# A change to a kernel

A Trainium2 kernel in raw Bass. Each change is traced through the code before it is run; then its result is given, and at the end why.

## The inputs

From the reference program:

~~~python
D_MODEL = 1024
BATCH = 1
SEQ = 256
DEPTH = 2
GRID_W = 64
CTX_LEN = 256
N_MIXERS = 3
N_LAYERS_A = (DEPTH + 2) // N_MIXERS
N_LAYERS_B = (DEPTH + 1) // N_MIXERS
N_LAYERS_C = DEPTH // N_MIXERS
N_MOD = 6
HEAD_DIM = 64
N_HEADS = D_MODEL // (2 * HEAD_DIM)
V_HEAD_DIM = 2 * HEAD_DIM
Q_BLOCK = 128
ROPE_THETA = 10000.0
D_FF = 4 * D_MODEL
HYENA_EMB_DIM = 33
HYENA_FILTER_ORDER = 64
HYENA_SHORT_WIDTH = 3
HYENA_DECAY_TARGET = 1e-2
HYENA_FAST_DECAY_PCT = 0.3
HYENA_SLOW_DECAY_PCT = 1.5
CONV_WIDTH = 31
NORM_EPS = 1e-6
LN_EPS = 1e-5
DEPTH_2 = 1
MIX = D_MODEL // 2
GM_CHUNK = 128
GM_GROUPS = 4
GM_GW = MIX // GM_GROUPS
CONV_WIDTH_2 = 4
LRU_BLOCKS = 8
LRU_BW = MIX // LRU_BLOCKS
LRU_C = 8.0
N_HEADS_2 = 8
HEAD_DIM_2 = MIX // N_HEADS_2
N_KV = 2
HPG = N_HEADS_2 // N_KV
CMP_LEN = 32
CMP_STRIDE = 16
SLC_LEN = 64
SLC_TOPN = 8
WIN = 512
NSA_Q = N_HEADS_2 * HEAD_DIM_2
NSA_KV = N_KV * HEAD_DIM_2
POOL_WINDOWS = (2, 4, 8, 16)
POOL_GROUPS = len(POOL_WINDOWS)
EPS = 1e-6
def setup_inputs(seed=0):
    out = dict(first_inputs(seed))
    for name, value in second_inputs(seed + 1).items():
        if name != "x":
            out[name + "_2"] = value
    return out
def setup_inputs(seed=0):
    import zlib
    import numpy as np
    out = dict(_drawn_inputs(seed))
    spreads = {}
    factors = {'hy_b_short': 2.827,
     'hy_b_out': 29.431,
     'gm_norm_g_2': 32.541,
     'gm_b_2': 27.744,
     'lru_ba_2': 64.0,
     'lru_bx_2': 51.35,
     'cmp_pe_2': 59.614,
     'pool_scale_2': 22.033,
     'router_b_group_2': 56.104,
     'router_b_expert_2': 42.949,
     'final_norm_g_2': 8.366,
     'attn_subln': 3.244,
     'hy_b_in': 4.776,
     'conv_b_2': 6.045,
     'lru_wa_2': 3.603,
     'norm2_g_2': 8.0}
    for name, (base, spread) in spreads.items():
        noise = np.random.default_rng([zlib.crc32(name.encode()), seed]).standard_normal(out[name].shape)
        drawn = base * np.exp(spread * noise) if base else spread * noise
        out[name] = jnp.asarray(drawn.astype(out[name].dtype))
    for name, factor in factors.items():
        out[name] = (out[name] * factor).astype(out[name].dtype)
    return out
~~~

## The kernel

This version passes the check below. Parts that the changes do not touch are left out, as marked.

~~~python
from contextlib import ExitStack
import math
import numpy as np
import concourse.bass as bass
from concourse import mybir
F32 = mybir.dt.float32
F32R = mybir.dt.float32r
ACT = mybir.ActivationFunctionType
ALU = mybir.AluOpType
AX = mybir.AxisListType.X
P = 128
D = 1024
KT = D // P
T = 256
TT = T // P
DFF = 4096
HEADS = 8
RING = 3
CW = 2048
EXPERTS = 16
DE = 512
MIX = 512
MT = MIX // P
NCMP = 15
CMP_STRIDE, CMP_LEN = 16, 32
HD = 64
LAM_INIT = 0.8 - 0.6 * math.exp(0.0)
SCALE = HD ** -0.5
# ... lines 29 to 31 left out
POOL_WINDOWS = (2, 4, 8, 16)
# ... lines 33 to 61 left out
    gate = lambda e: [mat("moe_w_gate_2", (0, e), 256 * j) for j in range(2)]
# ... lines 63 to 68 left out
    after = {w: 1 for w in range(12)}
# ... lines 70 to 77 left out
        for _ in range(after.get(w, 0)):
# ... lines 79 to 83 left out
STREAM, AT, MODS = weight_stream()
N_CHUNKS = len(STREAM)
I_QKV, I_AO, I_MLP0, I_HY, I_HO, I_MLP1, I_PROJ, I_BR, I_WO, I_MOE = (AT[w] for w in (0, 12, 16, 48, 60, 64, 96, 112, 136, 140))
# ... lines 87 to 120 left out
NCONST_B = _at
# ... lines 122 to 132 left out
    first = (p % 32) < 16
# ... lines 134 to 136 left out
    inv = (f(10000.0) ** (-(np.arange(16, dtype=f)) / f(16))).astype(f)
# ... lines 138 to 147 left out
    for qt in range(2):
# ... lines 149 to 151 left out
    rec = np.stack([1.0 / np.minimum(t + 1, w) for w in POOL_WINDOWS]).astype(f)
# ... lines 153 to 169 left out
def program(nc, A, out, upto="all"):
# ... lines 171 to 177 left out
    def s(name):
        if name not in sems:
            sems[name] = stack.enter_context(nc.semaphore(name))
        return sems[name]
    def up(value, n=None, step=0):
        return value if n is None else n * step + value
# ... lines 184 to 196 left out
        before = 0
# ... lines 198 to 213 left out
    class Chain:
# ... lines 215 to 222 left out
        def enter(self, n, step):
            self.start, self.n, self.step = self.count, n, step
        def leave(self, turns):
            assert self.count == self.start + self.step, (self.count - self.start, self.step)
            self.count, self.n, self.step = self.start + self.step * turns, None, 0
    with stack:
        def alloc(where, name, shape, dt=F32):
            return where.enter_context(nc.sbuf_tensor(name, [P, *shape], dt))
        raw = alloc(stack, "raw", [RING, CW])
        macc = alloc(stack, "macc", [RING, 256])
        whi = alloc(stack, "whi", [RING, CW], F32R)
        wlo = alloc(stack, "wlo", [RING, CW], F32R)
# ... lines 235 to 238 left out
        sq = alloc(stack, "sq", [KT, T])
# ... lines 240 to 248 left out
        hdn = alloc(stack, "hdn", [T])
        ps = stack.enter_context(nc.psum_tensor("ps", [P, 8, 512], F32))
# ... lines 251 to 282 left out
        with ExitStack() as st:
            gm = alloc(st, "gm", [2, MT, T])
            gate = alloc(st, "gate", [MT, T])
            rec = alloc(st, "rec", [MT, T + 3])
            qn = alloc(st, "qn", [MT, T])
# ... lines 288 to 293 stand in the diff
            w1c = alloc(st, "w1c", [2, CMP_LEN * HD])
            w2c = alloc(st, "w2c", [2, HD])
            conb = alloc(st, "conb", [NCONST_B])
# ... lines 297 to 307 stand in the diff
        with ExitStack() as st:
            comb = alloc(st, "comb", [EXPERTS, T])
            sg = alloc(st, "sg", [DE // P, T])
            hmid = alloc(st, "hmid", [DE // P, T])
            ehi = alloc(st, "ehi", [DE // P, T], F32R)
            elo = alloc(st, "elo", [DE // P, T], F32R)
            wr = alloc(st, "wr", [KT, 20])
# ... lines 315 to 322 left out
        def pcol(name, a=0, k=None):
            c0, n = PCOL[name]
            return par[:, c0 + a:c0 + (a + k if k else n)]
# ... lines 326 to 328 left out
        ones, ident, rot = ccol("ones"), ccol("ident"), ccol("rot")
        def over_tiles(x, n):
            return x.unsqueeze(1).to_broadcast([P, n, x.shape[1]])
        def over_cols(x, w):
            return x.unsqueeze(2).to_broadcast([P, x.shape[1], w])
        def f32(x):
            return x.bitcast(F32)
        def mod_scale(layer, part, who):
            return modv[:, layer * 48 + part * 8:layer * 48 + part * 8 + 8, who]
        lamv = std[:]
        zfeat, fw1, fw2 = y[:, 0, :], y[:, 1, 0:HD], y[:, 1, HD:3 * HD].rearrange("p (a d) -> p a d", a=2)
# ... lines 340 to 359 stand in the diff
            W = A["weights"]
            for dst, src in [(cvec[:], A["cvec"]), (con[:], A["const"]), (par[:], A["params"]),
                             (lamv, A["attn_lambda"].partition_broadcast(P))]:
                sp.dma_start(dst, src).then_inc(s("small_loaded"), 16)
            sp.dma_start(h[:], A["x"]).then_inc(s("x_loaded"), 16)
            for j in range(4):
                if j == 2:
                    sp.dma_start(ctx[:], A["ctx"]).then_inc(s("ctx_loaded"), 16)
                sp.dma_start(mstart[:, 2 * j:2 * j + 2, :], A["mod_start"][:, 2 * j:2 * j + 2, :]).then_inc(s(f"start_loaded{j}"), 16)
# ... lines 369 to 383 left out
        @block.gpsimd
        def _(pool):
            if on("hyena"):
                pool.wait_ge(s("chunk_used"), I_HY)
                for dst, src in [(fwo[0:HD, :], A["hy_filt_w_out"]), (dft[:], A["dft"]), (idft[:], A["idft"])]:
# ... lines 389 to 396 stand in the diff
                for b in (lruw[:], rec[:, :, 0:3], xd[:, :, 0:16]):
                    ins = nc.gpsimd.memset(b, 0.0)
                ins.then_inc(s("lru_clear"), 1)
                pool.wait_ge(s("lru_clear"), 1)
                for w, name in enumerate(("lru_wa", "lru_wx")):
                    for o in range(2):
                        pool.dma_start(lruw[o * HD:(o + 1) * HD, w, :, o * HD:(o + 1) * HD], A[name][o]).then_inc(s("lru_loaded"), 16)
            if on("all"):
                pool.wait_ge(s("chunk_used"), I_MOE)
                for dst, src in [(wr[:], A["router_w"]), (rb[:], A["router_b"].partition_broadcast(P)), (order4[:], A["order4"])]:
                    pool.dma_start(dst, src).then_inc(s("router_loaded"), 16)
        @block.tensor
        def _(pe):
            mm = nc.tensor.matmul
            def three(o, w0, w1, x0, x1, first, last, **kw):
                mm(o, w0, x0, start=first, stop=False, **kw)
                mm(o, w1, x0, start=False, stop=False, **kw)
                return mm(o, w0, x1, start=False, stop=last, **kw)
            def three_rows(mm, o, a0, a1, w0, w1, first, last):
                mm(o, a0, w0, start=first, stop=False)
                mm(o, a0, w1, start=False, stop=False)
                return mm(o, a1, w0, start=False, stop=last)
            def weights_ready(i, n=None, step=0):
# ... lines 420 to 426 stand in the diff
                    for x_i, (x0, x1) in enumerate(xs):
                        o = bank_of(m, x_i)
                        for k in range(kts):
                            if x_wait and m == 0 and x_i == len(xs) - 1:
                                for c, part in cuts(x_wait, "lo"):
                                    if part.start == k:
                                        pe.wait_ge(*nth(x_wait, "lo", c + 1))
# ... lines 434 to 439 stand in the diff
                tt = 0
                for x0, x1 in xs:
                    for t0 in range(TT):
                        o = out_of(tt)
                        tt += 1
                        for k in range(KT):
# ... lines 446 to 451 left out
            def modulation(i, q, n=None, step=0, turn=0):
                pe.wait_ge(s("mod_drained"), up(q + 1, n, turn))
# ... lines 454 to 516 left out
            for i, g, q in items(I_QKV, I_ATT):
# ... lines 518 to 524 left out
                if g < 4:
                    ins = tiles(i, lambda m, x_i: ps[:, b + m, x_i * T:(x_i + 1) * T], [con_x, lat],
                                x_wait="x" if g == 0 else None)
# ... lines 528 to 536 left out
            def scores(u):
                hd, qt = divmod(u, 2)
# ... lines 539 to 581 left out
            def mlp(layer, tag, i0):
# ... lines 583 to 597 left out
                for i, g, q in items(*out_span(layer)):
# ... lines 599 to 607 left out
                    used(tiles(i, lambda m, _: ps[:, 2 * (m0 % 2) + m, 0:T], [(hid_hi, hid_lo)], k0=8 * kg,
                               first=kg == 0, last=kg == 3))
# ... lines 610 to 662 left out
            u_parts = (uhi, ulo)
# ... lines 664 to 682 left out
            def nsa_scores(u):
                j, g, qt = head(u)
# ... lines 685 to 691 left out
            def nsa_turn(u):
                j, g, qt = head(u)
# ... lines 694 to 701 left out
            def nsa_values(u):
                j, g, qt = head(u)
# ... lines 704 to 712 left out
                mm(o, vc[0:NCMP, g * HD:(g + 1) * HD], cmp_t[:, qt * 8 + g * 4 + j, :], start=False, stop=True).then_inc(s("nsa_out"), 1)
            if on("mixer"):
                sum_squares("mix_in", 5)
                for g in range(16):
                    i = I_PROJ + g
                    if g >= 4:
                        pe.wait_ge(s("proj_drained"), g - 3)
# ... lines 720 to 722 left out
                    elif g == 5:
                        ins = by_token(i, lambda tt: ps[:, g % 4, tt * 256:tt * 256 + 24], [u_parts], 24)
                    else:
                        ins = tiles(i, lambda m, _: ps[:, g % 4, m * T:(m + 1) * T], [u_parts], x_wait="mix_in" if g == 0 else None)
                    used(ins)
                    if g == 2:
# ... lines 729 to 795 stand in the diff
            if on("all"):
                sum_squares("moe_in", 5)
                pe.wait_ge(*nth("moe_in", "lo", 4))
                pe.wait_ge(s("router_lo"), 1)
                for t0 in range(TT):
                    for k in range(KT):
# ... lines 802 to 845 left out
        def _(act):
            fn = nc.scalar.activation
            def split(i, n=None, step=0):
                if i >= n_chunks and n is None or i in MODS:
                    return
                sl = i % RING
                act.wait_ge(s(f"raw_loaded{sl}"), up(16 * (i // RING + 1), n, 16 * step // RING))
                if i >= RING:
                    act.wait_ge(s("chunk_used"), up(i - RING + 1, n, step))
                fn(whi[:, sl, :], raw[:, sl, :], ACT.Copy).then_inc(s("hi_ready"), 1)
            def product(i, n=None, step=0):
                act.wait_ge(s("chunk_used"), up(i + 1, n, step))
# ... lines 858 to 917 left out
            def exps(u):
# ... lines 919 to 921 left out
                for p in range(2):
                    ins = fn(ebuf[:, u % 2, p, :], ps[:, 2 * (u % 2) + p, :], ACT.Exp, scale=SCALE,
                             bias=small[:, 4 * (u % 2) + p:4 * (u % 2) + p + 1],
# ... lines 925 to 967 left out
            def relu_squared(tag, g, c, n=None, step=0):
# ... lines 969 to 972 left out
                dst = hid_hi[:, 2 * c:2 * c + 2, :] if n is None else hid_hi[:, bass.ds(n * (2 * step) + 2 * c, 2), :]
                fn(dst, r, ACT.Square).then_inc(s("mlp_hid_hi"), 1)
            def mlp(layer, tag, i0, prev):
# ... lines 976 to 978 left out
                slots, turns, rest, body, _ = mlp_plan(layer)
# ... lines 980 to 1018 left out
            if on("hyena"):
# ... lines 1020 to 1024 left out
                for g in range(12):
# ... lines 1026 to 1030 left out
                    first = (16, 8, 0)[g // 4] + 2 * (g % 4)
# ... lines 1032 to 1050 left out
            def halves(m):
                return m.rearrange("p (m t) -> p m t", m=2)
            def head(u):
                return u // 4, (u // 2) % 2, u % 2
            def part(name, b, src):
                act.wait_ge(s(name + "_ready"), 1)
                fn(yhi[:, b:b + MT, :], src, ACT.Copy).then_inc(s(name + "_hi"), 1)
            if on("mixer"):
# ... lines 1059 to 1063 left out
                for g in range(16):
# ... lines 1065 to 1070 left out
                        act.sem_inc(s("proj_drained"), 1)
# ... lines 1072 to 1083 left out
                    elif g in (10, 11):
                        fn(xd[:, a, 16:16 + T], halves(src), ACT.Copy).then_inc(s("proj_drained"), 1)
                    elif g in (12, 13):
                        fn(vg[:, :, (g - 12) * 256:(g - 12) * 256 + 256], halves(src), ACT.Gelu_apprx_tanh).then_inc(s("proj_drained"), 1)
                    else:
                        fn(ug[:, a, :], halves(src), ACT.Gelu_apprx_tanh).then_inc(s("proj_drained"), 1)
                    split(I_PROJ + g + RING)
                    if g == 3:
                        act.wait_ge(s("cmp_hidden"), 1)
                        fn(hidc[:, :, 0:NCMP], ps[:, 4, 0:32].rearrange("p (c n) -> p c n", c=2)[:, :, 0:NCMP], ACT.Gelu_apprx_tanh)\
                            .then_inc(s("cmp_gelu"), 1)
                    if g == 5:
                        act.wait_ge(s("cmp_out"), 1)
                        fn(kc[:, 0:NCMP], ps[:, 5, 0:NCMP], ACT.Copy)
                        fn(vc[0:NCMP, :].rearrange("p (g d) -> p g d", g=2), ps[0:NCMP, 6:8, 0:HD], ACT.Copy).then_inc(s("cmp_stored"), 1)
                act.wait_ge(s("proj_drained"), 16)
                for n in range(TT):
# ... lines 1101 to 1130 stand in the diff
                        if u >= 2:
                            act.wait_ge(s("nsa_turned"), u - 1)
                        for b in range(2):
                            w = 4 * (u % 2) + b
                            ins = fn(nsa_e[:, u % 2, b, 0:(qt + 1) * P], ps[:, u % 2, b * T:b * T + (qt + 1) * P], ACT.Exp, scale=SCALE,
                                     bias=sm[:, 8 + w:9 + w], accum_out=sm[:, 16 + w:17 + w])
                        ins.then_inc(s("nsa_exps"), 1)
                    if 2 <= u <= 17:
# ... lines 1139 to 1141 left out
                        if v >= 2:
                            act.wait_ge(s("nsa_out"), v - 1)
                        fn(nsa_t[:, 2 * (v % 2):2 * (v % 2) + n // 2, :].rearrange("p a c -> p (a c)"), ps[:, 2 + v % 2, 0:n * P], ACT.Copy)\
                            .then_inc(s("nsa_copied"), 1)
                    if u >= 7 and (u - 3) % 4 == 0 or u == 19:
# ... lines 1147 to 1162 stand in the diff
                    split(I_WO + g + RING)
            if on("all"):
                next_squares("moe_in", "mixed")
                root("moe_in", 5)
                act.wait_ge(s("router_loaded"), 48)
                fn(wrhi[:], wr[:], ACT.Copy).then_inc(s("router_hi"), 1)
                high("moe_in", y, uhi)
                act.wait_ge(s("group_shifted"), 1)
                fn(ro[:, 2], ro[:, 1], ACT.Exp).then_inc(s("group_exp"), 1)
                act.wait_ge(s("top_gap"), 1)
                fn(ro[:, 12, :, 0:1], ro[:, 11, :, 0:1], ACT.Exp).then_inc(s("top_exp"), 1)
                def silu(i, j, n=None):
# ... lines 1175 to 1177 left out
                    fn(sg[:, 2 * j:2 * j + 2, :], halves(ps[:, j, :]), ACT.Silu).then_inc(s("moe_silu"), 1)
# ... lines 1179 to 1210 left out
        def _(dve):
            tt, ts, stt = nc.vector.tensor_tensor, nc.vector.tensor_scalar, nc.vector.scalar_tensor_tensor
            chain = Chain(dve, "dve_chain")
            def split(i, n=None, step=0):
                if i >= n_chunks and n is None:
                    return
                sl = i % RING
                if i in MODS:
                    weigh(i, n, step)
                    return
                dve.wait_ge(s("hi_ready"), up(weights_up_to(i), n, weights_up_to(i + step) - weights_up_to(i)))
                tt(wlo[:, sl, :], raw[:, sl, :], f32(whi[:, sl, :]), ALU.subtract).then_inc(s("lo_ready"), 1)
# ... lines 1223 to 1234 left out
            def modulation(i, q, n=None, step=0, turn=0):
                dve.wait_ge(s("chunk_used"), up(i + 1, n, step))
                t0 = START_TILES + 2 * q
                dst = slice(t0, t0 + 2) if n is None else bass.ds(n * (2 * turn) + t0, 2)
                b0 = PCOL["b_mod"][0]
                bias = par[:, b0 + t0:b0 + t0 + 2] if n is None else par[:, bass.ds(n * (2 * turn) + (b0 + t0), 2)]
# ... lines 1241 to 1456 left out
            if on("hyena"):
# ... lines 1458 to 1471 left out
                for half in range(2):
# ... lines 1473 to 1475 left out
                    vc, vs, hc, hs = ps[:, c:c + 2, :], ps[:, d:d + 2, :], spec[:, 0:2, a], spec[:, 2:4, a]
# ... lines 1477 to 1498 left out
            def halves(m):
                return m.rearrange("p (m t) -> p m t", m=2)
            def head(u):
                return u // 4, (u // 2) % 2, u % 2
            def low_part(name, b, src):
                dve.wait_ge(s(name + "_hi"), 1)
                tt(ylo[:, b:b + MT, :], src, f32(yhi[:, b:b + MT, :]), ALU.subtract).then_inc(s(name + "_lo"), 1)
# ... lines 1506 to 1545 left out
            if on("mixer"):
# ... lines 1547 to 1554 left out
                for g in range(16):
# ... lines 1556 to 1559 left out
                    if g == 8:
                        dve.wait_ge(s("proj_drained"), 8)
                        dve.wait_ge(s("lru_clear"), 1)
                        dve.wait_ge(s("cmp_hidden"), 1)
# ... lines 1564 to 1566 left out
                    if 9 <= g <= 11:
# ... lines 1568 to 1571 left out
                        else:
                            ins.then_inc(s("rec_conved"), 1)
                    if g == 12:
                        dve.wait_ge(s("proj_drained"), 12)
                        trailing_sums()
                dve.wait_ge(s("v_std"), 1)
                chain(nc.vector.reciprocal(sm[:, 4:6], sm[:, 2:4]))
# ... lines 1579 to 1635 stand in the diff
                    w = 8 + 4 * (u % 2)
                    sc = ps[:, u % 2, :].rearrange("p (b k) -> p b k", b=2)
                    diag = sc[:, :, qt * P:(qt + 1) * P]
                    chain(tt(diag, diag, over_tiles(causal, 2), ALU.add))
                    chain(nc.vector.tensor_reduce(sm[:, w + 2:w + 4], sc[:, :, 0:(qt + 1) * P], AX, ALU.max))
                    ts(sm[:, w:w + 2], sm[:, w + 2:w + 4], -SCALE, None, ALU.mult).then_inc(s("nsa_max"), 1)
                def nsa_weights(u):
                    j, g, qt = head(u)
                    dve.wait_ge(s("nsa_exps"), u + 1)
                    w = 16 + 4 * (u % 2)
                    r = sm[:, w + 2:w + 4]
                    hh = g * 4 + j
                    chain(nc.vector.reciprocal(r, sm[:, w:w + 2]))
                    chain(tt(r, r, gates[:, qt, 3 * hh + 1:3 * hh + 3], ALU.mult))
                    for b in range(2):
# ... lines 1651 to 1658 stand in the diff
                        nsa_weights(u - 1)
                    if u >= 7 and (u - 3) % 4 == 0 or u == 19:
                        j = (u - 3) // 4 - 1
# ... lines 1662 to 1686 stand in the diff
                low("merged", y, uhi, ulo)
                for g in range(4):
                    dve.wait_ge(s("chunk_used"), I_WO + g + 1)
                    a = slice(2 * g, 2 * g + 2)
                    ins = tt(h[:, a, :], h[:, a, :], halves(ps[:, g, :]), ALU.add)
                    ins.then_inc(s("h"), 1)
                    split(I_WO + g + RING)
            if on("all"):
                prenorm("moe_in", h, y, pcol("norm2"))
                dve.wait_ge(s("router_hi"), 1)
                tt(wrlo[:], wr[:], f32(wrhi[:]), ALU.subtract).then_inc(s("router_lo"), 1)
# ... lines 1698 to 1787 left out
def laid_out(x):
# ... lines 1789 to 1791 left out
    for i, (name, lead, r0, rows, cols) in enumerate(STREAM):
# ... lines 1793 to 1799 left out
        width = CW // k
# ... lines 1801 to 1841 left out
~~~

## The check

Each version is built for the chip and then run in the instruction-level simulator with its race detector on. The run must end, and the outputs must be finite and agree with the reference within bounds. A version can fail by a data race, a semaphore race, a deadlock, NaN or inf, wrong values, a read of memory that it has not written, or a refusal by the build. The simulator fills memory that was never written with NaN and refuses most reads of bytes that still belong to an earlier tile.

## Change 1, to the kernel above

~~~diff
--- before.py
+++ after.py
@@ -288,6 +288,7 @@
             ksw = alloc(st, "ksw", [2, T])
             vsw = alloc(st, "vsw", [TT, 256])
             xd = alloc(st, "xd", [MT, T + 16])
+            gated = alloc(st, "gated", [KT, T])
             yhi = alloc(st, "yhi", [4 * MT, T], F32R)
             with ExitStack() as st2:
                 ylo = alloc(st2, "ylo", [4 * MT, T], F32R)
@@ -297,11 +298,8 @@
             gmw = alloc(st, "gmw", [MT, P])
             gmb = alloc(st, "gmb", [MT, P])
             lruw = alloc(st, "lruw", [2, MT, P])
-            poolw = alloc(st, "poolw", [MT, P])
-            cpe = alloc(st, "cpe", [2, CMP_LEN])
             hidc = alloc(st, "hidc", [2, 16])
             kc = alloc(st, "kc", [16])
-            vc = alloc(st, "vc", [P])
             gates = alloc(st, "gates", [TT, 24])
             lru = alloc(st, "lru", [12, MT])
             sm = alloc(st, "sm", [64])
@@ -340,20 +338,25 @@
         farg, frnd, fpar = y[:, 2, :], y[:, 3, :], y[:, 5, 0:4]
         decay = y[:].rearrange("p (t a) c -> p t (a c)", t=TT)
         tapf, tapb = sq[:, 0:4, :].rearrange("p (t a) c -> p t (a c)", t=TT), sq[:, 4:8, :].rearrange("p (t a) c -> p t (a c)", t=TT)
+        poolw = macc[:].rearrange("p a c -> p (a c)")[:, 0:MT * P].rearrange("p (m c) -> p m c", m=MT)
+        vc, cpe = hdn[:, 0:P], hdn[:, P:P + 2 * CMP_LEN].rearrange("p (c l) -> p c l", c=2)
         def bcol(name):
             c0, n = CONST_B[name]
             return conb[:, c0:c0 + n]
-        ug, vg, gated = gm[:, 0], gm[:, 1].rearrange("p (t a) c -> p t (a c)", t=TT), gm[:].rearrange("p a m t -> p (a m) t")
+        ug, vg = gm[:, 0], gm[:, 1].rearrange("p (t a) c -> p t (a c)", t=TT)
+        mixb = gm[:].rearrange("p a m t -> p (a m) t")
         causal, tril = bcol("causal"), bcol("tril")
         blocks = sq[:, 0:4, :].rearrange("p a c -> p (a c)")[:, 0:2 * CMP_LEN * NCMP].rearrange("p (c l n) -> p c l n", c=2, l=CMP_LEN)
         cmp_t = sq[0:NCMP].rearrange("p a c -> p (a c)").rearrange("p (u q) -> p u q", u=16)
         cmp_p = sq[:, 0, 0:2 * HEADS * NCMP].rearrange("p (t h n) -> p t h n", t=TT, h=HEADS)
-        nsa_e = y[:, 0:4, :].rearrange("p (a b) k -> p a b k", a=2)
-        nsa_t = y[:, 4:8, :]
+        nsa_e = mixb[:, 0:4, :].rearrange("p (a b) k -> p a b k", a=2)
+        nsa_t = mixb[:, 4:8, :]
         slot_of = {n: MT * b for b, n in enumerate(BRANCH_ORDER)}
         TAPS_BANK = {(0, 0): 2, (0, 1): 4, (1, 0): 4, (1, 1): 6}
         SPEC_BANK = {(0, 0): 6, (0, 1): 2, (1, 0): 6, (1, 1): 4}
         CONV_BANKS = ((2, 3, 4, 5), (6, 7, 0, 1))
+        MID = {t: (2 * (t - 9) if t < 15 else t - 3) for t in range(9, 22)}
+        END = {**{t: 2 * (t - 9) + 1 for t in range(9, 15)}, 21: 19}
         block = stack.enter_context(nc.Block())
         @block.sync
         def _(sp):
@@ -389,8 +392,8 @@
                     pool.dma_start(dst, src).then_inc(s("hyena_loaded"), 16)
             if on("mixer"):
                 pool.wait_ge(s("chunk_used"), I_PROJ)
-                for dst, src in [(cpe[:], A["cmp_pe"]), (conb[:], A["const_b"]), (gmw[:], A["gm_ws"]),
-                                 (gmb[:].rearrange("p a b -> p (a b)"), A["gm_b"].partition_broadcast(P)), (poolw[:], A["pool_w"])]:
+                for dst, src in [(cpe, A["cmp_pe"]), (conb[:], A["const_b"]), (gmw[:], A["gm_ws"]),
+                                 (gmb[:].rearrange("p a b -> p (a b)"), A["gm_b"].partition_broadcast(P)), (poolw, A["pool_w"])]:
                     pool.dma_start(dst, src).then_inc(s("mixer_loaded"), 16)
                 for dst, src in [(w1c[:], A["cmp_w1"]), (w2c[:], A["cmp_w2"])]:
                     pool.dma_start(dst, src).then_inc(s("cmp_loaded"), 16)
@@ -420,7 +423,7 @@
                 pe.wait_ge(s("lo_ready"), up(i + 1, n, step))
             def used(ins):
                 ins.then_inc(s("chunk_used"), 1)
-            def tiles(i, bank_of, xs, kts=8, width=2, cols=T, k0=0, first=True, last=True, x_wait=None):
+            def tiles(i, bank_of, xs, kts=8, width=2, cols=T, k0=0, first=True, last=True, x_wait=None, between=None):
                 sl = i % RING
                 span = P * width
                 for m in range(width):
@@ -434,6 +437,8 @@
                             w = k * span + m * P
                             ins = three(o, whi[:, sl, w:w + P], wlo[:, sl, w:w + P], x0[:, k0 + k, :], x1[:, k0 + k, :],
                                         first and k == 0, last and k == kts - 1)
+                    if between and m == width // 2 - 1:
+                        between()
                 return ins
             def by_token(i, out_of, xs, ncols=256):
                 sl = i % RING
@@ -729,67 +734,77 @@
                         compress()
                     if g == 4:
                         compress_out()
-                pe.wait_ge(s("v_normed"), 1)
-                pe.wait_ge(s("cmp_stored"), 1)
-                for n in range(TT):
-                    for g in range(MT):
-                        ins = mm(ps[:, 4 + g // 2, (g % 2) * T + n * P:(g % 2) * T + (n + 1) * P], vg[:, n, g * P:(g + 1) * P], gmw[:, g, :],
-                                 start=True, stop=True)
-                ins.then_inc(s("gm_mixed"), 1)
-                pe.wait_ge(s("pooled"), 1)
-                for g in range(MT):
-                    ins = mm(ps[:, 6 + g // 2, (g % 2) * T:(g % 2 + 1) * T], poolw[:, g, :], xd[:, g, 16:16 + T], start=True, stop=True)
-                ins.then_inc(s("pool_mapped"), 1)
-                pe.wait_ge(s("rec_conved"), 1)
-                pe.wait_ge(s("lru_loaded"), 16 * 4)
-                pe.wait_ge(s("proj_drained"), 16)
-                for w in range(2):
-                    for m in range(MT):
-                        ins = mm(ps[:, 2 * w + m // 2, (m % 2) * T:(m % 2 + 1) * T], lruw[:, w, m, :], sq[:, m, :], start=True, stop=True)
-                ins.then_inc(s("rec_gates"), 1)
-                pe.wait_ge(s("lru_done"), 1)
-                pe.wait_ge(s("pool_lo"), 1)
-                pe.wait_ge(s("gm_lo"), 1)
-                for qt in range(2):
-                    for g in range(2):
-                        a = slice(g * HD, (g + 1) * HD)
-                        for j in range(4):
-                            ins = mm(ps[:, 4 + 2 * qt + g, 16 * j:16 * j + NCMP], qn[a, j, qt * P:(qt + 1) * P], kc[a, 0:NCMP], start=True, stop=True)
-                ins.then_inc(s("cmp_scores"), 1)
-                pe.wait_ge(s("cmp_weights"), 1)
-                for u in range(16):
-                    ins = nc.tensor.transpose(ps[0:NCMP, u // 4, (u % 4) * P:(u % 4 + 1) * P], cmp_p[:, u // 8, u % 8, :], ident)
-                ins.then_inc(s("cmp_turned"), 1)
-                pe.wait_ge(s("cmp_t_ready"), 1)
-                for u in range(19):
+                def beside(t):
+                    if t == 0:
+                        pe.wait_ge(s("pooled"), 1)
+                        pe.wait_ge(s("cmp_stored"), 1)
+                        for g in range(MT):
+                            ins = mm(ps[:, 4 + g // 2, (g % 2) * T:(g % 2 + 1) * T], poolw[:, g, :], xd[:, g, 16:16 + T], start=True, stop=True)
+                        ins.then_inc(s("pool_mapped"), 1)
+                    if t == 1:
+                        pe.wait_ge(s("v_normed"), 1)
+                        pe.wait_ge(s("proj_drained"), 16)
+                        for n in range(TT):
+                            for g in range(MT):
+                                ins = mm(ps[:, g // 2, (g % 2) * T + n * P:(g % 2) * T + (n + 1) * P], vg[:, n, g * P:(g + 1) * P], gmw[:, g, :],
+                                         start=True, stop=True)
+                        ins.then_inc(s("gm_mixed"), 1)
+                    if t == 2:
+                        pe.wait_ge(s("rec_conved"), 1)
+                        pe.wait_ge(s("lru_loaded"), 16 * 4)
+                        pe.wait_ge(s("pool_lo"), 1)
+                        for w in range(2):
+                            for m in range(MT):
+                                ins = mm(ps[:, 2 + 2 * w + m // 2, (m % 2) * T:(m % 2 + 1) * T], lruw[:, w, m, :], sq[:, m, :], start=True, stop=True)
+                        ins.then_inc(s("rec_gates"), 1)
+                    if t == 6:
+                        pe.wait_ge(s("gm_ready"), 1)
+                        pe.wait_ge(s("rec_tanh"), 2)
+                        for qt in range(2):
+                            for g in range(2):
+                                a = slice(g * HD, (g + 1) * HD)
+                                for j in range(4):
+                                    ins = mm(ps[:, 2 * qt + g, 16 * j:16 * j + NCMP], qn[a, j, qt * P:(qt + 1) * P], kc[a, 0:NCMP], start=True, stop=True)
+                        ins.then_inc(s("cmp_scores"), 1)
+                    if t == 8:
+                        pe.wait_ge(s("cmp_weights"), 1)
+                        for u in range(16):
+                            ins = nc.tensor.transpose(ps[0:NCMP, u // 4, (u % 4) * P:(u % 4 + 1) * P], cmp_p[:, u // 8, u % 8, :], ident)
+                        ins.then_inc(s("cmp_turned"), 1)
+                def attend(u):
+                    if u == 0:
+                        pe.wait_ge(s("cmp_t_ready"), 1)
                     if u < 16:
                         nsa_scores(u)
                     if 2 <= u <= 17:
                         nsa_turn(u - 2)
-                    if 3 <= u:
+                    if 3 <= u <= 18:
                         nsa_values(u - 3)
-                pe.wait_ge(s("nsa_out_lo"), 4)
+                for t in range(24):
+                    n, g = divmod(t, 6)
+                    i = I_BR + t
+                    if g < 2:
+                        if n:
+                            pe.wait_ge(s("br_free"), 2 * n)
+                    elif g < 4:
+                        pe.wait_ge(s("mg_free"), 4 * n + g - 1)
+                    elif g == 4:
+                        pe.wait_ge(s("mg_free"), 4 * n + 4)
+                        for name, count in (("gm_lo", 1), ("pool_lo", 1), ("lru_lo", 1), ("nsa_out_lo", 4))[n:n + 1]:
+                            pe.wait_ge(s(name), count)
+                    else:
+                        pe.wait_ge(s("br_free"), 2 * n + 1)
+                    weights_ready(i)
+                    mid = (lambda: attend(MID[t])) if t in MID else None
+                    if g < 4:
+                        used(tiles(i, lambda m, _: ps[:, 6 + g % 2, m * T:(m + 1) * T], [u_parts], between=mid))
+                    else:
+                        used(tiles(i, lambda m, _: ps[:, 6 + m // 2, (m % 2) * T:(m % 2 + 1) * T], [(yhi, ylo)], kts=MT, width=4, k0=MT * n,
+                                   between=mid))
+                    beside(t)
+                    if t in END:
+                        attend(END[t])
                 pe.wait_ge(s("nsa_out_hi"), 4)
-                with pe.Fori(0, 4) as n:
-                    for g in range(6):
-                        i = I_BR + g
-                        if g < 4:
-                            pe.wait_ge(s("mg_free"), up(g + 1, n, 4))
-                        else:
-                            pe.wait_ge(s("br_free"), up(g - 3, n, 2))
-                        weights_ready(i, n, 6)
-                        if g < 4:
-                            used(tiles(i, lambda m, _: ps[:, g, m * T:(m + 1) * T], [u_parts]))
-                        else:
-                            w = i % RING
-                            for m in range(4):
-                                o = ps[:, 2 * g - 4 + m // 2, (m % 2) * T:(m % 2 + 1) * T]
-                                for k in range(MT):
-                                    x0, x1 = (v[:, bass.ds(n * MT + k, 1), :].rearrange("p a t -> p (a t)") for v in (yhi, ylo))
-                                    c = k * 512 + m * P
-                                    ins = three(o, whi[:, w, c:c + P], wlo[:, w, c:c + P], x0, x1, k == 0, k == MT - 1)
-                            used(ins)
-                pe.wait_ge(s("mg_free"), 20)
                 for g in range(4):
                     weights_ready(I_WO + g)
                     used(tiles(I_WO + g, lambda m, _: ps[:, g, m * T:(m + 1) * T], [u_parts], x_wait="merged" if g == 0 else None))
@@ -1101,30 +1116,37 @@
                     ins = fn(sq[:, 4 + 2 * n:6 + 2 * n, :].rearrange("p a c -> p (a c)"), vg[:, n, :], ACT.Square, accum_out=sm[:, n:n + 1])
                 chain(ins)
                 fn(sm[:, 2:4], sm[:, 0:2], ACT.Sqrt, bias=eps, scale=1.0 / MIX).then_inc(s("v_std"), 1)
-                part("gm", slot_of[0], y[:, 0:MT, :])
-                act.wait_ge(s("pool_mapped"), 1)
-                for g in range(MT):
-                    ins = fn(yhi[:, slot_of[3] + g, :], ps[:, 6 + g // 2, (g % 2) * T:(g % 2 + 1) * T], ACT.Copy, scale=pcol("pool_scale", g, 1))
-                ins.then_inc(s("pool_hi"), 1)
-                act.wait_ge(s("rec_gates"), 1)
-                act.wait_ge(s("gm_lo"), 1)
-                for w in range(2):
-                    for m in range(MT):
-                        ins = fn(y[:, 4 * w + m, :], ps[:, 2 * w + m // 2, (m % 2) * T:(m % 2 + 1) * T], ACT.Tanh, scale=0.5,
-                                 bias=lru[:, 8 + w, m:m + 1])
-                    ins.then_inc(s("rec_tanh"), 1)
-                act.wait_ge(s("rec_rate"), 1)
-                fn(rec[:, :, 0:T], y[:, 0:4, :], ACT.Tanh).then_inc(s("rate_tanh"), 1)
-                act.wait_ge(s("rate_tanh"), 1)
-                fn(y[:, 0:4, :], y[:, 0:4, :], ACT.Exp, scale=-1.0).then_inc(s("decay_ready"), 1)
-                act.wait_ge(s("rec_power"), 1)
-                fn(rec[:, :, 0:T], rec[:, :, 0:T], ACT.Sqrt).then_inc(s("rec_root"), 1)
-                part("lru", slot_of[1], rec[:, :, 0:T])
-                act.wait_ge(s("cmp_shifted"), 1)
-                fn(cmp_p, cmp_p, ACT.Exp, scale=SCALE).then_inc(s("cmp_exp"), 1)
-                act.wait_ge(s("cmp_turned"), 1)
-                fn(cmp_t, ps[0:NCMP, 0:4, :].rearrange("p b (u q) -> p (b u) q", u=4), ACT.Copy).then_inc(s("cmp_t_ready"), 1)
-                for u in range(20):
+                def beside(t):
+                    if t == 0:
+                        act.wait_ge(s("pool_mapped"), 1)
+                        for g in range(MT):
+                            ins = fn(yhi[:, slot_of[3] + g, :], ps[:, 4 + g // 2, (g % 2) * T:(g % 2 + 1) * T], ACT.Copy, scale=pcol("pool_scale", g, 1))
+                        ins.then_inc(s("pool_hi"), 1)
+                    if t == 2:
+                        part("gm", slot_of[0], y[:, 0:MT, :])
+                        act.wait_ge(s("rec_gates"), 1)
+                        for w in range(2):
+                            for m in range(MT):
+                                ins = fn(mixb[:, 4 * w + m, :], ps[:, 2 + 2 * w + m // 2, (m % 2) * T:(m % 2 + 1) * T], ACT.Tanh, scale=0.5,
+                                         bias=lru[:, 8 + w, m:m + 1])
+                            ins.then_inc(s("rec_tanh"), 1)
+                    if t == 3:
+                        act.wait_ge(s("rec_rate"), 1)
+                        fn(rec[:, :, 0:T], mixb[:, 0:4, :], ACT.Tanh).then_inc(s("rate_tanh"), 1)
+                        act.wait_ge(s("rate_tanh"), 1)
+                        fn(mixb[:, 0:4, :], mixb[:, 0:4, :], ACT.Exp, scale=-1.0).then_inc(s("decay_ready"), 1)
+                    if t == 4:
+                        act.wait_ge(s("rec_power"), 1)
+                        fn(rec[:, :, 0:T], rec[:, :, 0:T], ACT.Sqrt).then_inc(s("rec_root"), 1)
+                    if t == 5:
+                        part("lru", slot_of[1], rec[:, :, 0:T])
+                    if t == 6:
+                        act.wait_ge(s("cmp_shifted"), 1)
+                        fn(cmp_p, cmp_p, ACT.Exp, scale=SCALE).then_inc(s("cmp_exp"), 1)
+                    if t == 8:
+                        act.wait_ge(s("cmp_turned"), 1)
+                        fn(cmp_t, ps[0:NCMP, 0:4, :].rearrange("p b (u q) -> p (b u) q", u=4), ACT.Copy).then_inc(s("cmp_t_ready"), 1)
+                def attend(u):
                     if u < 16:
                         j, g, qt = head(u)
                         act.wait_ge(s("nsa_max"), u + 1)
@@ -1147,16 +1169,22 @@
                         j = (u - 3) // 4 - 1
                         act.wait_ge(s("nsa_out"), 4 * j + 4)
                         fn(yhi[:, slot_of[2] + j, :], ps[:, 4 + j % 2, 0:T], ACT.Copy).then_inc(s("nsa_out_hi"), 1)
-                act.drain().then_inc(s("mg_free"), 4)
-                with act.Fori(0, 4) as n:
-                    for g in range(6):
-                        i = I_BR + g
-                        product(i, n, 6)
-                        if g < 4:
-                            act.wait_ge(s("gated_free"), up(1 + g // 2, n, 2))
-                            fn(gated[:, 2 * g:2 * g + 2, :], halves(ps[:, g, :]), ACT.Tanh, scale=0.5).then_inc(s("mg_tanh"), 1)
-                            act.drain().then_inc(s("mg_free"), 1)
-                        split(i + RING, n, 6)
+                for t in range(24):
+                    n, g = divmod(t, 6)
+                    i = I_BR + t
+                    if t in MID:
+                        attend(MID[t])
+                    product(i)
+                    if g < 4:
+                        if n:
+                            act.wait_ge(s("gated_free"), 2 * n - 1 + g // 2)
+                        fn(gated[:, 2 * g:2 * g + 2, :], halves(ps[:, 6 + g % 2, :]), ACT.Tanh, scale=0.5).then_inc(s("mg_tanh"), 1)
+                        act.wait_ge(s("mg_tanh"), 4 * n + g + 1)
+                        act.sem_inc(s("mg_free"), 1)
+                    split(i + RING)
+                    beside(t)
+                    if t in END:
+                        attend(END[t])
                 high("merged", y, uhi)
                 for g in range(4):
                     product(I_WO + g)
@@ -1579,57 +1607,65 @@
                 for n in range(TT):
                     ins = ts(vg[:, n, :], vg[:, n, :], sm[:, 4 + n:5 + n], None, ALU.mult)
                 ins.then_inc(s("v_normed"), 1)
-                dve.wait_ge(s("gm_mixed"), 1)
-                for g in range(MT):
-                    ins = stt(y[:, g, :].rearrange("p (n t) -> p n t", n=TT), halves(ps[:, 4 + g // 2, (g % 2) * T:(g % 2 + 1) * T]),
-                              pcol("gm_norm", g, 1), over_tiles(gmb[:, g, :], TT), ALU.mult, ALU.add)
-                chain(ins)
-                tt(y[:, 0:MT, :], y[:, 0:MT, :], ug, ALU.mult).then_inc(s("gm_ready"), 1)
-                dve.wait_ge(s("cmp_hidden"), 1)
-                low_part("gm", slot_of[0], y[:, 0:MT, :])
-                dve.wait_ge(s("pool_hi"), 1)
-                for g in range(MT):
-                    b = slot_of[3] + g
-                    ins = stt(ylo[:, b, :], ps[:, 6 + g // 2, (g % 2) * T:(g % 2 + 1) * T], pcol("pool_scale", g, 1), f32(yhi[:, b, :]),
-                              ALU.mult, ALU.subtract)
-                ins.then_inc(s("pool_lo"), 1)
-                rate, inp, pw = y[:, 0:4, :], y[:, 4:8, :], rec[:, :, 0:T]
-                dve.wait_ge(s("rec_tanh"), 1)
-                for m in range(MT):
-                    ins = ts(rate[:, m, :], rate[:, m, :], 1.0, lru[:, 3, m:m + 1], ALU.add, ALU.mult)
-                ins.then_inc(s("rec_rate"), 1)
-                dve.wait_ge(s("rec_tanh"), 2)
-                chain(stt(inp, inp, 1.0, sq[:, 0:4, :], ALU.add, ALU.mult))
-                dve.wait_ge(s("decay_ready"), 1)
-                chain(tt(sq[:, 4:8, :], rate, rate, ALU.mult))
-                stt(pw, sq[:, 4:8, :], 1.0, pw, ALU.add, ALU.mult).then_inc(s("rec_power"), 1)
-                dve.wait_ge(s("rec_root"), 1)
-                chain(stt(inp, inp, 0.5, pw, ALU.mult, ALU.mult))
-                for m in range(MT):
-                    ins = nc.vector.tensor_tensor_scan(sq[:, m, :], rate[:, m, :], inp[:, m, :], 0.0, ALU.mult, ALU.add)
-                chain(ins)
-                tt(pw, sq[:, 0:4, :], gate[:], ALU.mult).then_inc(s("lru_ready"), 1)
-                low_part("lru", slot_of[1], pw)
-                dve.wait_ge(s("lru_lo"), 1)
-                dve.sem_inc(s("lru_done"), 1)
-                dve.wait_ge(s("cmp_scores"), 1)
-                for qt in range(2):
-                    for g in range(2):
-                        ins = tt(cmp_p[:, qt, 4 * g:4 * g + 4], ps[:, 4 + 2 * qt + g, 0:64].rearrange("p (h n) -> p h n", n=16)[:, :, 0:NCMP],
-                                 over_tiles(bcol("cmask")[:, qt * NCMP:(qt + 1) * NCMP], 4), ALU.add)
-                chain(ins)
                 flat = cmp_p.rearrange("p t h n -> p (t h) n")
                 top, inv = sm[:, 24:40], sm[:, 40:56]
-                chain(nc.vector.tensor_reduce(top, flat, AX, ALU.max))
-                tt(flat, flat, over_cols(top, NCMP), ALU.subtract).then_inc(s("cmp_shifted"), 1)
-                dve.wait_ge(s("cmp_exp"), 1)
-                chain(nc.vector.tensor_reduce(top, flat, AX, ALU.add))
-                chain(nc.vector.reciprocal(inv, top))
-                for qt in range(2):
-                    ins = stt(inv[:, 8 * qt:8 * qt + 8], inv[:, 8 * qt:8 * qt + 8], bcol("cvalid")[:, qt:qt + 1],
-                              gates[:, qt, :].rearrange("p (h b) -> p b h", b=3)[:, 0, :], ALU.mult, ALU.mult)
-                chain(ins)
-                tt(flat, flat, over_cols(inv, NCMP), ALU.mult).then_inc(s("cmp_weights"), 1)
+                rate, inp, pw = mixb[:, 0:4, :], mixb[:, 4:8, :], rec[:, :, 0:T]
+                def beside(t):
+                    if t == 0:
+                        dve.wait_ge(s("pool_hi"), 1)
+                        for g in range(MT):
+                            b = slot_of[3] + g
+                            ins = stt(ylo[:, b, :], ps[:, 4 + g // 2, (g % 2) * T:(g % 2 + 1) * T], pcol("pool_scale", g, 1), f32(yhi[:, b, :]),
+                                      ALU.mult, ALU.subtract)
+                        ins.then_inc(s("pool_lo"), 1)
+                    if t == 1:
+                        dve.wait_ge(s("gm_mixed"), 1)
+                        for g in range(MT):
+                            ins = stt(y[:, g, :].rearrange("p (n t) -> p n t", n=TT), halves(ps[:, g // 2, (g % 2) * T:(g % 2 + 1) * T]),
+                                      pcol("gm_norm", g, 1), over_tiles(gmb[:, g, :], TT), ALU.mult, ALU.add)
+                        chain(ins)
+                        tt(y[:, 0:MT, :], y[:, 0:MT, :], ug, ALU.mult).then_inc(s("gm_ready"), 1)
+                        dve.wait_ge(s("cmp_hidden"), 1)
+                    if t == 2:
+                        low_part("gm", slot_of[0], y[:, 0:MT, :])
+                    if t == 3:
+                        dve.wait_ge(s("rec_tanh"), 1)
+                        for m in range(MT):
+                            ins = ts(rate[:, m, :], rate[:, m, :], 1.0, lru[:, 3, m:m + 1], ALU.add, ALU.mult)
+                        ins.then_inc(s("rec_rate"), 1)
+                        dve.wait_ge(s("rec_tanh"), 2)
+                        chain(stt(inp, inp, 1.0, sq[:, 0:4, :], ALU.add, ALU.mult))
+                    if t == 4:
+                        dve.wait_ge(s("decay_ready"), 1)
+                        chain(tt(sq[:, 4:8, :], rate, rate, ALU.mult))
+                        stt(pw, sq[:, 4:8, :], 1.0, pw, ALU.add, ALU.mult).then_inc(s("rec_power"), 1)
+                    if t == 5:
+                        dve.wait_ge(s("rec_root"), 1)
+                        chain(stt(inp, inp, 0.5, pw, ALU.mult, ALU.mult))
+                        for m in range(MT):
+                            ins = nc.vector.tensor_tensor_scan(sq[:, m, :], rate[:, m, :], inp[:, m, :], 0.0, ALU.mult, ALU.add)
+                        chain(ins)
+                        tt(pw, sq[:, 0:4, :], gate[:], ALU.mult).then_inc(s("lru_ready"), 1)
+                    if t == 6:
+                        low_part("lru", slot_of[1], pw)
+                        dve.wait_ge(s("lru_lo"), 1)
+                        dve.wait_ge(s("cmp_scores"), 1)
+                        for qt in range(2):
+                            for g in range(2):
+                                ins = tt(cmp_p[:, qt, 4 * g:4 * g + 4], ps[:, 2 * qt + g, 0:64].rearrange("p (h n) -> p h n", n=16)[:, :, 0:NCMP],
+                                         over_tiles(bcol("cmask")[:, qt * NCMP:(qt + 1) * NCMP], 4), ALU.add)
+                        chain(ins)
+                        chain(nc.vector.tensor_reduce(top, flat, AX, ALU.max))
+                        tt(flat, flat, over_cols(top, NCMP), ALU.subtract).then_inc(s("cmp_shifted"), 1)
+                    if t == 7:
+                        dve.wait_ge(s("cmp_exp"), 1)
+                        chain(nc.vector.tensor_reduce(top, flat, AX, ALU.add))
+                        chain(nc.vector.reciprocal(inv, top))
+                        for qt in range(2):
+                            ins = stt(inv[:, 8 * qt:8 * qt + 8], inv[:, 8 * qt:8 * qt + 8], bcol("cvalid")[:, qt:qt + 1],
+                                      gates[:, qt, :].rearrange("p (h b) -> p b h", b=3)[:, 0, :], ALU.mult, ALU.mult)
+                        chain(ins)
+                        tt(flat, flat, over_cols(inv, NCMP), ALU.mult).then_inc(s("cmp_weights"), 1)
                 def nsa_max(u):
                     j, g, qt = head(u)
                     dve.wait_ge(s("nsa_scores"), u + 1)
@@ -1651,8 +1687,9 @@
                         e = nsa_e[:, u % 2, b, 0:(qt + 1) * P]
                         ins = ts(e, e, r[:, b:b + 1], None, ALU.mult)
                     ins.then_inc(s("nsa_weights"), 1)
-                dve.wait_ge(s("cmp_turned"), 1)
-                for u in range(20):
+                def attend(u):
+                    if u == 0:
+                        dve.wait_ge(s("cmp_turned"), 1)
                     if u < 16:
                         nsa_max(u)
                     if 1 <= u <= 16:
@@ -1662,25 +1699,25 @@
                         b = slot_of[2] + j
                         dve.wait_ge(s("nsa_out_hi"), j + 1)
                         tt(ylo[:, b, :], ps[:, 4 + j % 2, 0:T], f32(yhi[:, b, :]), ALU.subtract).then_inc(s("nsa_out_lo"), 1)
-                dve.wait_ge(s("nsa_out"), 16)
-                chain(nc.vector.memset(y[:], 0.0))
-                dve.drain().then_inc(s("br_free"), 2)
-                dve.drain().then_inc(s("gated_free"), 2)
-                with dve.Fori(0, 4) as n:
-                    chain.enter(n, 4)
-                    for g in range(6):
-                        i = I_BR + g
-                        if g >= 4:
-                            a = slice(4 * (g - 4), 4 * (g - 4) + 4)
-                            dve.wait_ge(s("mg_tanh"), up(4, n, 4))
-                            dve.wait_ge(s("chunk_used"), up(i + 1, n, 6))
-                            src = ps[:, 2 * g - 4:2 * g - 2, :].rearrange("p b (m t) -> p (b m) t", m=2)
-                            chain(stt(sq[:, a, :], gated[:, a, :], 1.0, src, ALU.add, ALU.mult))
-                            dve.sem_inc(s("br_free"), 1)
-                            dve.sem_inc(s("gated_free"), 1)
-                            chain(tt(y[:, a, :], y[:, a, :], sq[:, a, :], ALU.add))
-                        split(i + RING, n, 6)
-                chain.leave(4)
+                for t in range(24):
+                    n, g = divmod(t, 6)
+                    i = I_BR + t
+                    if t in MID:
+                        attend(MID[t])
+                    if g >= 4:
+                        a = slice(4 * (g - 4), 4 * (g - 4) + 4)
+                        dve.wait_ge(s("mg_tanh"), 4 * n + 4)
+                        dve.wait_ge(s("chunk_used"), i + 1)
+                        src = ps[:, 6:8, :].rearrange("p b (m t) -> p (b m) t", m=2)
+                        chain(stt(gated[:, a, :] if n else y[:, a, :], gated[:, a, :], 1.0, src, ALU.add, ALU.mult))
+                        dve.sem_inc(s("br_free"), 1)
+                        if n:
+                            chain(tt(y[:, a, :], y[:, a, :], gated[:, a, :], ALU.add))
+                        dve.sem_inc(s("gated_free"), 1)
+                    split(i + RING)
+                    beside(t)
+                    if t in END:
+                        attend(END[t])
                 for c in range(2):
                     a = slice(4 * c, 4 * c + 4)
                     ts(y[:, a, :], y[:, a, :], 0.5, None, ALU.mult).then_inc(s("normed"), 1)
~~~

### Trace

1. Hunks, in order.
 - Allocation: adds `gated` (8192 B per partition); drops `poolw`, `cpe`, `vc` (2048+256+512 B).
 - Views: `poolw` becomes 512 columns of `macc` (768); `vc` and `cpe` become columns 0:128 and 128:192 of `hdn` (256). `mixb` names `gm`; `nsa_e`, `nsa_t` move from `y` to `mixb`. `MID`, `END` are added.
 - Pool queue: the DMA targets become these views. `tiles` gets `between`.
 - PE, ACT, DVE: 24 branch chunks are unrolled on banks 6 and 7, with `beside(t)` and `attend(u)` woven in. Gating matmuls move to banks 0,1; pool to 4,5; lru gates to 2..5; cmp scores to 0..3.
 - The initial credits on `mg_free`, `br_free`, `gated_free`, the `y` memset, and the waits on `lru_done`, `nsa_out` 16 and `mg_free` 20 are gone.

2. Space. Growth is 8192-2816 = 5376 B. Many allocations are left out, so no total can be formed. `ylo` is 4096 floats and is released before `w1c` (also 4096 floats), so those two can still share bytes.

3. Does the first `ylo` write hit `w1c` still being read? DVE `beside(0)` writes the pool slot before the `cmp_hidden` wait in `beside(1)`. The projection loop at `g == 8` already has `dve.wait_ge(s("cmp_hidden"), 1)`, ahead on the same queue.

4. Views. The DMA into `macc` and `hdn` follows `pool.wait_ge(s("chunk_used"), I_PROJ)`. The exact users of `macc` and `hdn` are left out; their names tie them to modulation and an earlier hidden layer. `vc = hdn[:, 0:P]` and `cpe` do not overlap. ACT writes `vc[0:NCMP]` before `cmp_stored`, and PE waits for that at t=0. The DVE function assigns its own local `vc` in the hyena part, and no printed DVE mixer line reads the outer one.

5. Bank 6 at t=0. PE writes it with no `br_free` or `mg_free` wait, and `cmp_stored` is awaited only afterwards, in `beside(0)`. ACT's `vc` copy reads banks 6:8. At projection g=15, PE has waited for `proj_drained` 12; ACT issues the last six of those drains after the `g == 5` copy, and the Trainium skill's PSUM page calls ScalarE's queue strict FIFO. Twelve drains include ones from g=6 onward, behind the copy, so the read is over. Projections use banks 0..3.

6. Counts on banks 6 and 7.
 - n=0: g=2 waits `mg_free` 1 (bank 6 drained), g=3 waits 2, g=4 waits 4, g=5 waits `br_free` 1.
 - n=1: g=0,1 wait `br_free` 2, posted at t=5; g=2 waits `mg_free` 5, posted at t=6.
 - n=3: g=0 waits `br_free` 6, g=4 waits `mg_free` 16, g=5 waits `br_free` 7. Every value equals what ACT or DVE has posted for the last reader, so the removed credits match the new formulas. ACT waits for `mg_tanh` 4n+g+1 before raising `mg_free`.

7. `gated`. ACT at n=1, g=0 waits 2*1-1+0 = 1; DVE posts 1 after t=4, for tiles 0:4. g=2 waits 2, for tiles 4:8. At n=3 the waits are 5 and 6. For n>0 the increment follows `chain(tt(y..., gated...))`, so the addition precedes the overwrite. At n=0 DVE writes `y[:, a]` outright, which replaces the memset. Columns 0:4 held gm; ACT's `part("gm")` read finishes before `gm_hi`, and DVE's `low_part("gm")` at t=2 waits for that before t=4.

8. `mixb`. ACT's tanh at t=2 overwrites `ug` and `vg`. `part("gm")` first waits for `gm_ready`, raised after DVE's product with `ug`, itself after `gm_mixed`, raised after PE read `vg`. `rate` and `inp` are last read in DVE `beside(5)`. `nsa_e` is first written at t=9, behind `nsa_max`, which DVE raises later.

9. Side banks.
 - Banks 4,5 at t=0: `cmp_stored` covers the old reads.
 - Banks 0,1 at t=1: `proj_drained` 16.
 - Banks 2..5 at t=2: `pool_lo` comes after both pool reads.
 - Banks 0..3 at t=6: `gm_ready` frees 0,1 and `rec_tanh` 2 frees 2,3.
 - Transposes at t=8: `cmp_weights` follows DVE's reads of the scores.
 - Scores at u=0: `cmp_t_ready` follows ACT's read of banks 0..3.
 No pair of engines is left in one bank there.

10. `sq`. Branch sums no longer use it, which matters because `cmp_t` fills all eight tiles of partitions 0..14 from t=8 to u=18. `cmp_p` is written at t=6 after the lru scan, behind DVE's wait for `lru_lo`; PE's gate matmuls read `sq` before `rec_tanh`.

11. Can the interleaving lock up? t=0: ACT's `pool_mapped` needs PE after chunk 0 and `pooled`, raised by DVE before its loop. t=1: `v_normed` precedes the loop. t=2: PE needs `pool_lo` from DVE `beside(0)`; ACT needs `gm_ready` from DVE `beside(1)`. t=4: PE needs `gm_lo`, given by DVE `beside(2)` after ACT's `gm_hi`. t=5: lru parts alternate ACT and DVE with no PE wait. t=6: DVE needs `cmp_scores`; PE needs only `br_free` 2 from t=5. t=8: `cmp_weights` comes from DVE `beside(7)`.

12. Attention order. `MID` gives 0,2,..,10 at t=9..14, then 12..18 at t=15..21; `END` gives 1,3,..,11 and 19 at t=21. All of 0..19 appear once, ascending. At t=10, PE's mid call turns head 0, whose weights DVE made at u=1, the end of t=9. ACT and DVE call `attend` before waiting for chunk t, and PE calls it before finishing chunk t, so no engine waits on a later step. At t=21 PE makes the last `nsa_out` (u=18); ACT and DVE at u=19 raise `nsa_out_hi` and `nsa_out_lo` to 4, needed by PE at t=22. The waits inside `nsa_scores` and its siblings are left out.

13. Slots. n=0..3 wait for gm, pool, lru, nsa, and `k0=MT * n` must match `BRANCH_ORDER`, which is left out and not altered. Even with pool and lru swapped, PE's `cmp_weights` wait at t=8 comes after `lru_lo`. `width=4` gives stride 512, matching the old `k * 512 + m * P`.

14. Tail. `high("merged")` overwrites `uhi` after ACT's `product` of chunk 23, so PE has read it. Banks 0..3 for the output projection were last read by ACT's exponents and copies, which PE's later turns and values depend on. The router DMA may land in the bytes of `gated`; it waits for `chunk_used` at I_MOE, reached only after the merge.

15. Weighing. No printed line yields a fault. The riskiest new access is the t=0 write to bank 6, closed by the wait for `proj_drained` at g=15. The residual risks are the unseen space total and unseen users of `macc` and `hdn`. The forecast is that the version passes.

Verdict before the run: it passes the check (chance of passing: 80 in 100).

### Result

The version passed the check.

## Why change 1 passed

A near version failed with a data race:

~~~text
RaceCondition: Single-core race (core 0)
WRITE(w1c) without proper synchronization with prior op WRITE(ylo) which is DVE instruction #1107, but this WRITE is only synchronized with DVE instructions through #1105.
Prior Instruction I-11663 : DVE TensorScalarPtr wait:S[pool_hi]>=1 out=[dt.float32r@ylo_set+1024:[[4096, 128], [1, 256]]] in=[dt.float32@ps_set+2048:[[4096, 128], [1, 256]], dt.float32@par_set+341:[[361, 128], [1, 1]], dt.float32@yhi_set+1024:[[4096, 128], [1, 256]]] op0=AluOpType.mult reverse0=False op1=AluOpType.subtract reverse1=False apply_transpose=False is_tensor_scalar_addr=False is_scalar_tensor_tensor=True is_tensor_tensor_scan=False negate_second_output=False 
[cut]
~~~

From that version to this one (the hunks that bear on the fault; 2 others are left out):

~~~diff
--- before.py
+++ after.py
@@ -289,4 +289,5 @@
             vsw = alloc(st, "vsw", [TT, 256])
             xd = alloc(st, "xd", [MT, T + 16])
+            gated = alloc(st, "gated", [KT, T])
             yhi = alloc(st, "yhi", [4 * MT, T], F32R)
             with ExitStack() as st2:
@@ -341,10 +339,11 @@
         decay = y[:].rearrange("p (t a) c -> p t (a c)", t=TT)
         tapf, tapb = sq[:, 0:4, :].rearrange("p (t a) c -> p t (a c)", t=TT), sq[:, 4:8, :].rearrange("p (t a) c -> p t (a c)", t=TT)
+        poolw = macc[:].rearrange("p a c -> p (a c)")[:, 0:MT * P].rearrange("p (m c) -> p m c", m=MT)
+        vc, cpe = hdn[:, 0:P], hdn[:, P:P + 2 * CMP_LEN].rearrange("p (c l) -> p c l", c=2)
         def bcol(name):
             c0, n = CONST_B[name]
             return conb[:, c0:c0 + n]
         ug, vg = gm[:, 0], gm[:, 1].rearrange("p (t a) c -> p t (a c)", t=TT)
-        over_w1c = w1c[:].rearrange("p c (a t) -> p (c a) t", t=T)
-        gated, mixb = over_w1c[:, 0:KT], over_w1c[:, KT:2 * KT]
+        mixb = gm[:].rearrange("p a m t -> p (a m) t")
         causal, tril = bcol("causal"), bcol("tril")
         blocks = sq[:, 0:4, :].rearrange("p a c -> p (a c)")[:, 0:2 * CMP_LEN * NCMP].rearrange("p (c l n) -> p c l n", c=2, l=CMP_LEN)
~~~

`w1c` is allocated after `ylo` is released, and both hold 4096 floats per partition, so they share bytes while the branch loop still keeps live low parts in `ylo`. That is where the version could most easily have broken.

`gated = alloc(st, "gated", [KT, T])`, placed before `ylo` and held by `st`, gives the tanh output bytes of its own. `mixb = gm[:]...` puts the other scratch on `gm`, whose `ug` and `vg` are finished by then. The views of `poolw`, `cpe` and `vc` in `macc` and `hdn` give back 2816 of the 8192 bytes.

The near version had `gated, mixb = over_w1c[:, 0:KT], over_w1c[:, KT:2 * KT]`, which lies over all sixteen `ylo` tiles. Its message names the DVE write at `ylo_set+1024`, tile 4, read from `ps_set+2048`, bank 4: the first pool low part. The later `WRITE(w1c)` is not printed. It is likely ACT's tanh into `gated[:, 4:6, :]` at t=2, which waits for nothing that covers `pool_lo`.

Ordering that pair alone would not help, because the pool low part is first read at t=10, long after t=2 (not run). The rule that decides, that writes to shared bytes must be ordered and live data must not be overwritten, comes from the message and the allocation order.

On a chip. No chip run of this version is shown, and a pass in the simulator leaves that open.

The trace in hindsight. The forecast was right. Step 2 saw that `ylo` and `w1c` share bytes and step 3 closed the early reads of `w1c`, but no step said that `gated` now lies outside both. Step 15 ranks bank 6 at t=0 highest instead.

Step 11, "PE needs only `br_free` 2 from t=5", is false: at t=6 PE also waits for `gm_ready` 1 and `rec_tanh` 2. Both come by t=2, so no cycle forms.

The other recounted numbers hold. The message's tile 4 puts pool in slot 1, as step 13 needed.

Steps 2, 4, 12 and 13 leaned on left-out lines. The pass settles the space total, and, for the simulator's run, the users of `macc` and `hdn` and the waits inside `nsa_scores`.

To carry over. When scratch is moved onto a buffer that looks finished, check which other name holds the same bytes through a released allocation, and whether that name's data is live at any point in the life of the scratch.
